# A change to a kernel

A Trainium2 kernel in raw Bass for eight cores. Each change is traced through the code before it is run; then its result is given, and at the end why.

## The reference

~~~python
import jax, jax.numpy as jnp
from jax import lax
import numpy as np
D_MODEL = 1024
BATCH = 8
SEQ = 2048
DEPTH = 1
DEC_BATCH = 128
DEC_SEQ = 8
PAST_LEN = 16384
PAGE_SIZE = 128
D_A = D_MODEL
D_B = D_MODEL
K_A = 3
K_B = 31
PLE_DIM = 256
EPS = 1e-6
LN_EPS = 1e-5
SPLITS = [D_A, 2 * D_A, 3 * D_A, 4 * D_A,
          4 * D_A + D_B, 4 * D_A + 2 * D_B, 4 * D_A + 3 * D_B,
          4 * D_A + 3 * D_B + D_MODEL]
D_IN = 4 * D_A + 3 * D_B + 2 * D_MODEL
kernel_name = "hybrid_shortconv_conformer_conv_decoder_step"
def _rmsnorm(x, g):
    xf = x.astype(jnp.float32)
    y = xf * lax.rsqrt(jnp.mean(xf * xf, axis=-1, keepdims=True) + EPS)
    return (y * g.astype(jnp.float32)).astype(x.dtype)
def _layernorm(x, g, b):
    xf = x.astype(jnp.float32)
    mu = jnp.mean(xf, axis=-1, keepdims=True)
    xc = xf - mu
    var = jnp.mean(xc * xc, axis=-1, keepdims=True)
    y = xc * lax.rsqrt(var + LN_EPS) * g.astype(jnp.float32) + b.astype(jnp.float32)
    return y.astype(x.dtype)
def _causal_dwconv(x_ext, w):
    c = x_ext.shape[-1]
    return lax.conv_general_dilated(
        x_ext, w[:, None, :].astype(x_ext.dtype), window_strides=(1,), padding='VALID',
        dimension_numbers=('NWC', 'WIO', 'NWC'), feature_group_count=c)
def _layer(h, p, buf_a, buf_b, g_mix, w_in, w_conv_a, w_out_a, w_conv_b, b_conv_b,
           ln_g, ln_b, w_out_b, w_o, w_pe, g_ple, w_pg):
    u = _rmsnorm(h, g_mix)
    proj = jnp.einsum('ntd,de->nte', u, w_in)
    a_b, a_c, a_h, a_z, b_v, b_g, b_z, gate_a, gate_b = jnp.split(proj, SPLITS, axis=-1)
    s = a_c * a_h
    ext_a = jnp.concatenate([buf_a.astype(s.dtype), s], axis=1)
    ya = a_b * _causal_dwconv(ext_a, w_conv_a) * jax.nn.silu(a_z)
    ya = jnp.einsum('ntc,cd->ntd', ya, w_out_a)
    new_buf_a = ext_a[:, -(K_A - 1):]
    v = b_v * jax.nn.sigmoid(b_g)
    ext_b = jnp.concatenate([buf_b.astype(v.dtype), v], axis=1)
    c = _causal_dwconv(ext_b, w_conv_b) + b_conv_b
    yb = jax.nn.silu(_layernorm(c, ln_g, ln_b)) * jax.nn.silu(b_z)
    yb = jnp.einsum('ntc,cd->ntd', yb, w_out_b)
    new_buf_b = ext_b[:, -(K_B - 1):]
    m = jax.nn.sigmoid(gate_a) * ya + jax.nn.sigmoid(gate_b) * yb
    h = h + jnp.einsum('ntd,de->nte', m, w_o)
    pe = jnp.einsum('ntp,pd->ntd', p.astype(h.dtype), w_pe)
    pg = jax.nn.sigmoid(jnp.einsum('ntd,de->nte', _rmsnorm(h, g_ple), w_pg))
    h = h + pg * pe
    return h, new_buf_a, new_buf_b
def setup_inputs(seed: int = 0) -> dict:
    key = jax.random.key(seed)
    ks = jax.random.split(key, 24)
    f32 = jnp.float32
    def nrm(k, shape, scale):
        return jax.random.normal(k, shape, f32) * scale
    return {
        "x_prompt": nrm(ks[0], (BATCH, SEQ, D_MODEL), 1.0),
        "x_sample": nrm(ks[1], (DEC_BATCH, DEC_SEQ, D_MODEL), 1.0),
        "state_conv_a": nrm(ks[2], (DEPTH, DEC_BATCH, K_A - 1, D_A), 1.0),
        "state_conv_b": nrm(ks[3], (DEPTH, DEC_BATCH, K_B - 1, D_B), 0.5),
        "p_prompt": nrm(ks[4], (DEPTH, BATCH, SEQ, PLE_DIM), 1.0),
        "p_sample": nrm(ks[5], (DEPTH, DEC_BATCH, DEC_SEQ, PLE_DIM), 1.0),
        "g_mix": 1.0 + nrm(ks[6], (DEPTH, D_MODEL), 0.02),
        "w_in": nrm(ks[7], (DEPTH, D_MODEL, D_IN), D_MODEL ** -0.5),
        "w_conv_a": nrm(ks[8], (DEPTH, K_A, D_A), K_A ** -0.5),
        "w_out_a": nrm(ks[9], (DEPTH, D_A, D_MODEL), D_A ** -0.5),
        "w_conv_b": nrm(ks[10], (DEPTH, K_B, D_B), K_B ** -0.5),
        "b_conv_b": nrm(ks[11], (DEPTH, D_B), 0.02),
        "ln_g": 1.0 + nrm(ks[12], (DEPTH, D_B), 0.02),
        "ln_b": nrm(ks[13], (DEPTH, D_B), 0.02),
        "w_out_b": nrm(ks[14], (DEPTH, D_B, D_MODEL), D_B ** -0.5),
        "w_o": nrm(ks[15], (DEPTH, D_MODEL, D_MODEL), D_MODEL ** -0.5),
        "w_pe": nrm(ks[16], (DEPTH, PLE_DIM, D_MODEL), PLE_DIM ** -0.5),
        "g_ple": 1.0 + nrm(ks[17], (DEPTH, D_MODEL), 0.02),
        "w_pg": nrm(ks[18], (DEPTH, D_MODEL, D_MODEL), D_MODEL ** -0.5),
        "g_final": 1.0 + nrm(ks[19], (D_MODEL,), 0.02),
    }
def reference(x_prompt, x_sample, state_conv_a, state_conv_b, p_prompt, p_sample,
              g_mix, w_in, w_conv_a, w_out_a, w_conv_b, b_conv_b, ln_g, ln_b,
              w_out_b, w_o, w_pe, g_ple, w_pg, g_final):
    n_p = x_prompt.shape[0]
    hp, hs = x_prompt, x_sample
    na_p, nb_p, na_s, nb_s = [], [], [], []
    for i in range(DEPTH):
        lw = (g_mix[i], w_in[i], w_conv_a[i], w_out_a[i], w_conv_b[i], b_conv_b[i],
              ln_g[i], ln_b[i], w_out_b[i], w_o[i], w_pe[i], g_ple[i], w_pg[i])
        za = jnp.zeros((n_p, K_A - 1, D_A), hp.dtype)
        zb = jnp.zeros((n_p, K_B - 1, D_B), hp.dtype)
        hp, ba, bb = _layer(hp, p_prompt[i], za, zb, *lw)
        na_p.append(ba)
        nb_p.append(bb)
        hs, sa, sb = _layer(hs, p_sample[i], state_conv_a[i], state_conv_b[i], *lw)
        na_s.append(sa)
        nb_s.append(sb)
    y_prompt = _rmsnorm(hp, g_final)
    y_sample = _rmsnorm(hs, g_final)
    return (y_prompt, y_sample, jnp.stack(na_p), jnp.stack(nb_p), jnp.stack(na_s), jnp.stack(nb_s))
~~~

## The kernel

This version passes the check below. Parts that the changes do not touch are left out, as marked.

~~~python
import contextlib
import numpy as np
import concourse.bass as bass
import concourse.mybir as mybir
from concourse.bass_utils import run_bass_kernel_spmd
F32 = mybir.dt.float32
BF16 = mybir.dt.bfloat16
AF = mybir.ActivationFunctionType
ALU = mybir.AluOpType
D = 1024
NCH = 8
EPS = 1e-6
# ... lines 13 to 37 left out
class Sched:
# ... lines 39 to 82 left out
    def emit(self, final_wait_eng="sp"):
# ... lines 84 to 94 left out
        with contextlib.ExitStack() as st:
# ... lines 96 to 130 left out
            def _(e):
                run("pe", e)
            @block.scalar
            def _(e):
                run("act", e)
            @block.vector
            def _(e):
                run("dve", e)
            @block.gpsimd
            def _(e):
                run("pool", e)
            @block.sync
            def _(e):
# ... lines 144 to 149 left out
def build_program():
# ... lines 151 to 179 left out
    with contextlib.ExitStack() as st:
# ... lines 181 to 247 left out
        for i in range(2):
            for q in range(8):
                span(f"R{i}_{q}", f"reg", 2 * RP * i, 2 * RP * (i + 1))
                span(f"Rs{i}_{q}", f"reg", 4 * RP + 2 * RS * i, 4 * RP + 2 * RS * (i + 1))
# ... lines 252 to 258 left out
        for k in range(NCH):
# ... lines 260 to 263 left out
            for u in range(2):
                span(f"ya{k}_{u}", f"y{k}", 0, 1)
# ... lines 266 to 268 left out
        for b in BLOCKS:
            w = 2 * b["wb"]
            for i in range(TW // w):
                span(f"tmp{w}_{i}", "tmp", w * i, w * i + w)
# ... lines 273 to 289 left out
        for b in BLOCKS:
            hw = NP * b["wb"] // b["pb"]
            for i in range((NXS * D - XT0) // hw):
                span(f"xt{hw}_{i}", "xsr", 4 * (XT0 + hw * i), 4 * (XT0 + hw * (i + 1)))
            if f"tmp{hw}_0" not in spans:
                for i in range(TW // hw):
                    span(f"tmp{hw}_{i}", "tmp", hw * i, hw * i + hw)
# ... lines 297 to 307 left out
        def kind(a):
            return a.split("_")[0] if a[:3] == "tmp" else a[:3].rstrip("0123456789_")
# ... lines 310 to 314 left out
        def go(S, plan):
# ... lines 316 to 325 left out
            def talloc():
# ... lines 327 to 329 left out
                return tmp[:, w * k:w * k + w], f"tmp{w}_{k}"
# ... lines 331 to 365 left out
            def wdone(n=1):
                t = wst["nd"]
                for _ in range(n):
# ... lines 369 to 390 left out
            def sample_hist(j):
                S.add("pool", lambda e: e.dma_start(
                    out=vts[j % 2][:, :, 0:240], in_=sb_d[128 * j:128 * j + 128, :, :]),
                    writes=[f"vts{j % 2}h"], dma=f"vts{j % 2}")
# ... lines 395 to 453 left out
            def fill(nf):
                for _ in range(nf):
# ... lines 456 to 515 left out
            def do_block(bi, blk):
                wb, pb = blk["wb"], blk["pb"]
                sw = wb - pb
                nb = NP // pb
                U = nb
# ... lines 521 to 552 left out
                def pph(a, u):
                    return a if U == 1 else a[:, u, :].rearrange("p (s n) -> p s n", s=2)
# ... lines 555 to 558 left out
                def s2_proj(j):
                    kv, kg = wcol(4, j), wcol(5, j)
                    for u in range(U):
                        s2_unit(j, u, kv, kg)
                        if u == U - 1:
                            wdone(2)
                        if pend_taps:
                            pend_taps.pop(0)()
                    s2_out(j)
# ... lines 568 to 571 left out
                def s2_ev(j, u, bv, bg):
                    v, vkeep, vn = j % 2, vkeeps[j % 3], f"vkeep{j % 3}_"
# ... lines 574 to 576 left out
                    S.add("dve", lambda e, bv=bv, tg=tg, u=u: e.scalar_tensor_tensor(
                        out=pph(vt[v], u), in0=pcols(two(tg)), scalar=1.0, in1=pcols(pp(bv)),
                        op0=ALU.add, op1=ALU.mult),
                        reads=pres(bv) + [tgr], writes=[f"vt{v}_{u}"])
                    if sw:
                        S.add("dve", lambda e, bv=bv, tg=tg, u=u: e.scalar_tensor_tensor(
                            out=vts[v][:, u, 240:304].rearrange("p (s n) -> p s n", s=2), in0=scols(two(tg)), scalar=1.0,
                            in1=scols(pp(bv)), op0=ALU.add, op1=ALU.mult),
                            reads=pres(bv) + [tgr], writes=[f"vts{v}_{u}"])
# ... lines 586 to 594 left out
                def s2_out(j):
                    v, vkeep, vn = j % 2, vkeeps[j % 3], f"vkeep{j % 3}_"
                    vres = [f"vt{v}_{u}" for u in range(U)]
                    kres = [f"{vn}{u}" for u in range(U)]
# ... lines 599 to 602 left out
                    if not last:
                        S.add("sp", lambda e: e.dma_start(out=vd[bi + 1][j, :, :, 0:HV].rearrange("s p w -> p s w"),
                                                          in_=vt[v][:, :, NP - HV:]),
                              reads=vres, writes=[f"vdh{bi + 1}_{j}_{ph}" for ph in range(2)], dma=f"vdh{v}")
                    kw = 64 if sw else 15
# ... lines 608 to 610 left out
                    if sw:
# ... lines 612 to 614 left out
                        S.add("sp", lambda e: e.dma_start(out=vsd[j].rearrange("s p w -> p s w"), in_=vts[v][:]),
                              reads=[f"vts{v}h"] + [f"vts{v}_{u}" for u in range(U)], writes=[f"vsd{j}"], dma=f"vsd{v}")
                    for q in range(8):
                        ph, s = q // 4, q % 4
                        S.add("sp", lambda e, q=q, ph=ph, s=s: e.dma_start(
                            out=R[v][16 * q:16 * q + 16, 0:RP - s - 1],
                            in_=vd[bi][j, ph, :, :].rearrange("(c g) w -> c (g w)", g=8)[:, s + 1:RP]),
                            reads=[f"vd{j}", f"vdh{bi}_{j}_{ph}"], writes=[f"R{v}_{q}"], dma=f"R{v}")
                    if sw:
                        for q in range(8):
                            ph, s = q // 4, q % 4
                            S.add("sp", lambda e, q=q, ph=ph, s=s: e.dma_start(
                                out=Rs[v][16 * q:16 * q + 16, 0:RS - 16 * s],
                                in_=vsd[j, ph, :, :].rearrange("(c g) w -> c (g w)", g=8)[:, 16 * s:RS]),
                                reads=[f"vsd{j}"], writes=[f"Rs{v}_{q}"], dma=f"Rs{v}")
                    ko = vs_d if sw else vk_d
# ... lines 631 to 633 left out
                def s2_conv(j):
                    v = j % 2
                    kc = wuse("cv", j) % NRING
                    rr = [f"R{v}_{q}" for q in range(8)] + [f"ring{kc}"]
                    if sw:
                        rr += [f"Rs{v}_{q}" for q in range(8)]
                    parts = [(palloc(), NP, WP, 4, R[v], pcols)]
                    if sw:
                        parts.append((palloc(), 64, WS, 64, Rs[v], scols))
                    for b, w, wr, step, src, _ in parts:
                        for r in range(2):
                            for i in range(4):
                                for g in range(4):
                                    wc = ((2 * g + r) * 4 + i) * 32
                                    c0 = wr * (2 * g + r) + step * i
# ... lines 649 to 654 left out
                    def ph(a):
                        return a[:, 0:n].rearrange("p (s n) -> p s n", s=nb)
                    te, ter = talloc()
                    to, tor = talloc()
                    S.alias[ter] = sorted(set(S.alias[ter]) | {ter + "0", ter + "1"})
                    S.alias[tor] = sorted(set(S.alias[tor]) | {tor + "0", tor + "1"})
                    for t in (ter, tor):
                        for i in range(2):
                            S.alias[t + str(i)] = [t] + S.alias[t]
                    for i, (b, w, wr, step, src, cols) in enumerate(parts):
                        out = [ps[:, b + r, 0:w].rearrange("p (s n) -> p s n", s=nb) for r in range(2)]
                        S.add("act", lambda e, out=out, cols=cols: e.activation(
                            out=cols(ph(te)), in_=out[0], func=AF.Identity, scale=vcol(V_MA), bias=vcol(V_BCONV, j)),
                            reads=[f"ps{b}", "vecs"], writes=[ter + str(i)])
                        S.add("act", lambda e, out=out, cols=cols: e.activation(
                            out=cols(ph(to)), in_=out[0], func=AF.Identity, scale=vcol(V_MB), bias=vcol(V_BCONVS, j)),
                            reads=[f"ps{b}", "vecs"], writes=[tor + str(i)])
                        S.add("dve", lambda e, out=out, cols=cols: e.scalar_tensor_tensor(
                            out=cols(ph(cbuf[:, j])), in0=out[1], scalar=vcol(V_MB), in1=cols(ph(te)),
                            op0=ALU.mult, op1=ALU.add),
                            reads=[f"ps{b + 1}", ter + str(i), "vecs"], writes=[f"c{j}_0"])
                        S.add("dve", lambda e, out=out, cols=cols: e.scalar_tensor_tensor(
                            out=cols(ph(to)), in0=out[1], scalar=vcol(V_MA), in1=cols(ph(to)), op0=ALU.mult, op1=ALU.add),
                            reads=[f"ps{b + 1}", tor + str(i), "vecs"], writes=[tor + str(i)])
                    S.add("dve", lambda e: e.stream_shuffle(cbuf[:, j, n:N], to[:, 0:n], SWAP),
                          reads=[tor + str(i) for i in range(len(parts))], writes=[f"c{j}_1"])
                    for p in range(2):
                        pend_sums.append(lambda p=p: s2_sums(j, p))
                def s2_sums(j, p):
                    r0, r1, cres = n * p, n * p + n, [f"c{j}_{p}"]
                    if j == 0:
                        S.add("act", lambda e, r0=r0, r1=r1: e.activation(out=accq[:, r0:r1], in_=cbuf[:, j, r0:r1],
                                                                          func=AF.Square),
                              reads=cres, writes=["accq"])
                        return
                    tq, tqr = talloc()
                    S.add("act", lambda e, tq=tq, r0=r0, r1=r1: e.activation(out=tq[:, 0:n], in_=cbuf[:, j, r0:r1],
                                                                             func=AF.Square),
                          reads=cres, writes=[tqr])
                    S.add("dve", lambda e, r0=r0, r1=r1: e.tensor_tensor(
                        out=accs[:, r0:r1], in0=(cbuf[:, 0, r0:r1] if j == 1 else accs[:, r0:r1]),
                        in1=cbuf[:, j, r0:r1], op=ALU.add),
                        reads=cres + [f"c0_{p}", "accs"], writes=["accs"])
                    S.add("dve", lambda e, tq=tq, r0=r0, r1=r1: e.tensor_tensor(
                        out=accq[:, r0:r1], in0=accq[:, r0:r1], in1=tq[:, 0:n], op=ALU.add),
                        reads=[tqr, "accq"], writes=["accq"])
                def ln_stats():
                    w = N // 4
                    b = palloc()
                    for i, (src, nm) in enumerate(((accs, "accs"), (accq, "accq"))):
                        for g in range(4):
                            S.add("pe", lambda e, i=i, g=g, src=src: e.matmul(
                                ps[32 * g:32 * g + 32, b + i, 0:w], lhsT=onesf[:, 0:32], rhs=src[:, w * g:w * g + w],
                                start=True, stop=True, tile_position=(0, 32 * g), skip_group_check=True),
                                reads=["onesf", nm], writes=[f"ps{b + i}"])
                    lt = tget()
                    tm, tv, ts = lt[0][:, 0:w], lt[0][:, w:2 * w], lt[0][:, 2 * w:4 * w]
                    tmr, tvr, tsr = lt[1][0] + "m", lt[1][0], lt[1][1]
                    S.alias[tmr] = [lt[1][0]] + S.alias[lt[1][0]]
                    S.alias[tvr] = sorted(set(S.alias[tvr]) | {tmr})
                    S.add("act", lambda e: e.activation(out=tm, in_=ps[:, b, 0:w], func=AF.Copy, scale=-1.0 / D),
                          reads=[f"ps{b}"], writes=[tmr])
                    S.add("act", lambda e: e.activation(out=tv, in_=ps[:, b, 0:w], func=AF.Square, scale=1.0 / D),
                          reads=[f"ps{b}"], writes=[tvr])
                    S.add("dve", lambda e: e.scalar_tensor_tensor(out=tv, in0=ps[:, b + 1, 0:w], scalar=1.0 / D, in1=tv,
                                                                  op0=ALU.mult, op1=ALU.subtract),
                          reads=[f"ps{b + 1}", tvr], writes=[tvr])
                    S.add("act", lambda e: e.activation(out=tv, in_=tv, func=AF.Ln, bias=epsb[:, 0:1]),
                          reads=[tvr, "epsb"], writes=[tvr])
                    S.add("act", lambda e: e.activation(out=ts[:, 0:w], in_=tv, func=AF.Exp, scale=-0.5),
                          reads=[tvr], writes=[tsr])
                    S.add("pool", lambda e: e.tensor_tensor(out=ts[:, w:2 * w], in0=tm, in1=ts[:, 0:w], op=ALU.mult),
                          reads=[tmr, tsr], writes=[tsr])
                    S.add("sp", lambda e: e.dma_start(
                        out=lnd[bi].rearrange("q (g w) -> g q w", g=4),
                        in_=ts[0:128:32, 0:2 * w].rearrange("p (q w) -> p q w", q=2)),
                        reads=[tsr], writes=["lnd"], dma="lnw")
                    for u in range(U):
                        for q, (dst, nm) in enumerate(((accs, "rstd"), (accq, "mrs"))):
                            S.add("sp", lambda e, u=u, q=q, dst=dst: e.dma_start(
                                out=rng(dst, u), in_=lnd[bi][q:q + 1, uw * u:uw * u + uw].to_broadcast([128, uw])),
                                reads=["lnd", ("accs", "accq")[q]], writes=[f"{nm}{u}"], dma=f"ln{nm}{u}")
                    tput(lt)
                def s3_chunk(j, mid=None):
                    flush(pend_taps)
                    S.add("pool", lambda e: e.tensor_copy(out=sext[:, :, 0:1], in_=halo_s[:, j, :].unsqueeze(2)),
                          reads=[f"halo_s{j}"], writes=["sexth"])
                    if sw:
                        S.add("pool", lambda e: e.tensor_copy(
                            out=sexts[:, :, 0:16], in_=hista[:, j, :].rearrange("p (s w) -> p s w", s=2)),
                            reads=["hista"], writes=["sextsh"])
                    kh, kc = wcol(2, j), wcol(1, j)
                    for u in range(U):
                        s3_s(u, proj(kh, u), proj(kc, u))
                        if pend_sums:
                            pend_sums.pop(0)()
                    wdone(2)
                    if U == 1 and pend_sums:
                        pend_sums.pop(0)()
                    ts = [s3_taps(j, u) for u in range(U)] if j == NCH - 1 else None
                    if mid:
                        mid()
                    kz, kb = wcol(3, j), wcol(0, j)
                    zs = [s3_z(u, proj(kz, u), proj(kb, u)) for u in range(U)]
                    wdone(2)
                    for u in range(U):
                        if ts is None:
                            pend_taps.append(lambda u=u: s3_gate(j, u, s3_taps(j, u), zs[u]))
                        else:
                            s3_gate(j, u, ts[u], zs[u])
                    pend_taps.append(lambda: s3_keep(j))
                def s3_taps(j, u):
                    wt = [vecs[:, V_WCA + 3 * j + k:V_WCA + 3 * j + k + 1] for k in range(3)]
                    t, r = talloc()
                    t2 = two(t)
                    parts = [("", "h", pcols, sext[:, :, 0:NP], sext[:, :, 1:1 + NP])]
                    if sw:
                        parts.append(("s", "sh", scols, sexts[:, :, 0:64], sexts[:, :, 16:80]))
                    for (q, qh, cols, prev, cur) in parts:
                        rres = [f"sext{q}_{i}" for i in range(U)] + [f"sext{qh}", "vecs"]
                        o, rq = cols(t2), r + q
                        S.add("dve", lambda e, o=o, prev=prev: e.tensor_scalar(
                            out=o, in0=pph(prev, u), scalar1=wt[0], scalar2=None, op0=ALU.mult),
                            reads=rres, writes=[rq])
                        for p in ((0, 1) if U == 1 else (u,)):
                            src = prev[:, 1, :] if p == 0 else cur[:, 0, :]
                            if U == 1:
                                oo = o[:, p, :]
                            else:
                                oo, src = o, src.rearrange("p (s n) -> p s n", s=2)
                            S.add("dve", lambda e, oo=oo, src=src: e.scalar_tensor_tensor(
                                out=oo, in0=src, scalar=wt[1], in1=oo, op0=ALU.mult, op1=ALU.add),
                                reads=rres + [rq], writes=[rq])
                        S.add("dve", lambda e, o=o, cur=cur: e.scalar_tensor_tensor(
                            out=o, in0=pph(cur, u), scalar=wt[2], in1=o, op0=ALU.mult, op1=ALU.add),
                            reads=rres + [rq], writes=[rq])
                    return t2, r
                def s3_gate(j, u, t, z):
                    t2, r = t
                    S.add("dve", lambda e: e.tensor_tensor(
                        out=yaT[:, j, uw * u:uw * u + uw].rearrange("p (s n) -> p s n", s=2), in0=t2,
                        in1=two(z[0]), op=ALU.mult),
                        reads=[r, r + "s", z[1]], writes=[f"ya{j}_{u}", r, r + "s"])
                def s3_keep(j):
                    sres = [f"sext_{u}" for u in range(U)]
                    sk = skeep[:, j, :].rearrange("p (s w) -> p s w", s=2)
                    if not last:
                        S.add("pool", lambda e: e.tensor_copy(out=halo_s[:, j, :].unsqueeze(2), in_=sext[:, :, NP:NP + 1]),
                              reads=sres, writes=[f"halo_s{j}"])
                    else:
                        S.add("pool", lambda e: e.tensor_copy(out=sk[:, :, 0:1], in_=sext[:, :, NP:NP + 1]),
                              reads=sres, writes=[f"skeep{j}"])
                    if sw:
                        S.add("pool", lambda e: e.tensor_copy(out=sk[:, :, 1:17], in_=sexts[:, :, 64:80]),
                              reads=[f"sexts_{u}" for u in range(U)], writes=[f"skeep{j}n"])
                def s3_s(u, bh, bc):
                    th, thr = talloc()
                    S.add("act", lambda e: e.activation(out=two(th), in_=pp(bh), func=AF.Copy),
                          reads=pres(bh), writes=[thr])
                    S.add("dve", lambda e: e.tensor_tensor(out=pph(sext[:, :, 1:1 + NP], u), in0=pcols(pp(bc)),
                                                           in1=pcols(two(th)), op=ALU.mult),
                          reads=pres(bc) + [thr], writes=[f"sext_{u}"])
                    if sw:
                        S.add("dve", lambda e: e.tensor_tensor(out=pph(sexts[:, :, 16:80], u), in0=scols(pp(bc)),
                                                               in1=scols(two(th)), op=ALU.mult),
                              reads=pres(bc) + [thr], writes=[f"sexts_{u}"])
                def s3_z(u, bz, bb):
                    tz, tzr = talloc()
                    S.add("act", lambda e: e.activation(out=two(tz), in_=pp(bz), func=AF.Silu),
                          reads=pres(bz), writes=[tzr])
                    S.add("dve", lambda e: e.tensor_tensor(out=two(tz), in0=pp(bb), in1=two(tz), op=ALU.mult),
                          reads=pres(bb) + [tzr], writes=[tzr])
                    return tz, tzr
                hf = n
                own = [(tmp[:, hf * i:hf * i + 2 * hf], [f"tmp{hf}_{i}", f"tmp{hf}_{i + 1}"], 0)
                       for i in range(0, TW // hf - 1, 2)]
                ext = [(xsa[:, XT0 + hf * i:XT0 + hf * i + 2 * hf], [f"xt{hf}_{i}", f"xt{hf}_{i + 1}"], 1)
                       for i in range(0, (NXS * D - XT0) // hf - 1, 2)]
                pool = ext + own
                pst = dict(ext=True)
                def tget(stay=False):
                    return pool.pop([i for i, t in enumerate(pool) if not (stay and t[2])][0])
                def tput(t):
                    if pst["ext"] or not t[2]:
                        pool.append(t)
                def tu(t, u):
                    return t[0][:, uw * u:uw * u + uw], t[1][u:u + 1] if U == 2 else t[1]
# ... lines 842 to 871 left out
                def g_pair(c0, ja, jb, evac, fill):
# ... lines 873 to 918 left out
                    for s in range(U):
# ... lines 920 to 939 left out
                zs = [(j, u) for j in range(NCH) for u in range(U)]
                def cres(j, u):
                    return [f"c{j}_{u}"] if U == 2 else [f"c{j}_0", f"c{j}_1"]
# ... lines 943 to 957 left out
                def z_part(j, u):
# ... lines 959 to 967 left out
                    if u == U - 1:
# ... lines 969 to 973 left out
                    def fin():
# ... lines 975 to 978 left out
                        if u == U - 1:
# ... lines 980 to 983 left out
                def gate_plain(j):
                    t_ = wuse("in", j, 7)
                    g = tget()
                    for u in range(U):
# ... lines 988 to 993 left out
                def o_part(br, j, u):
                    src, sres = (yaT, "ya") if br == "a" else (cbufb, "yb")
                    keep = br == "a" and j < len(tas)
                    if u == 0:
                        held[br, j] = wuse("o" + br, j)
                        if keep and tan[j][:3] == "acc":
                            S.alias[tan[j]] = [f"{'rstd' if tan[j] == 'accs' else 'mrs'}{i}" for i in range(U)]
                    t_, g = held[br, j], tg[br, j]
                    b = palloc()
                    yield from halves(t_, src, lambda k, c0: [f"{sres}{k}" + (f"_{u}" if br == "a" else "")], u, b)
                    if u == U - 1:
# ... lines 1005 to 1017 left out
                    if u == U - 1:
# ... lines 1019 to 1024 left out
                def step():
                    while fq:
                        try:
                            next(fq[0])
                            return True
                        except StopIteration:
                            fq.pop(0)
                    return False
                def queue(*parts):
                    for p in parts:
                        br, j, *us_ = p
                        for u in us_ or range(U):
                            if u < U:
                                fq.append(z_part(j, u) if br == "z" else o_part(br, j, u))
                def rest():
                    while step():
                        pass
                def use_pairs(*p):
                    pairs[:] = p
                    pair_ctr[0] = 0
                def run_parts(*parts):
                    units = []
                    for p in parts:
                        units += [p] if p[0] == "do" else [(p[0], p[1], u) for u in p[2:] or range(U)]
                    n = sum(p[0] != "do" for p in units)
                    for p in units:
                        if p[0] == "do":
                            p[1]()
                        else:
                            n -= 1
                            use_pairs((3, 1, 0, 2)[n % 4])
                            queue(p)
                            rest()
                def gates(br, c0, ja, jb, *parts):
                    queue(*parts)
                    use_pairs(2, 3)
                    tg[br, ja], tg[br, jb] = g_pair(c0, ja, jb, ev_gate, step)
# ... lines 1062 to 1206 left out
                    S.add("act", lambda e: e.activation(out=Bt[:, 1], in_=Bt[:, 1], func=AF.Copy, scale=rsd[:, c:c + 1]),
                          reads=[f"Bh{sl}1", f"rsd{c}"], writes=[f"Bh{sl}1"])
                    for h in range(2):
                        S.add(("sp", "act")[h], lambda e, h=h, row0=tiles[ti]: e.dma_start(
                            out=y_d[row0:row0 + 128, 512 * h:512 * h + 512], in_=Bt[:, h]),
                            reads=[f"Bh{sl}{h}"], dma=f"yl{h}")
                if bi == 0:
                    xo = [(xn[0], "xn0"), (xn[1], "xn1"), (xb[0], "xb0"), (xb[1], "xb1")]
                    kw = {}
                    def mm(h, c, which=(0, 1)):
                        if c not in kw:
                            kw[c] = (wcol(4, c), wcol(5, c))
                        for i in which:
                            mm8(4 * c + 2 * i, kw[c][i], uT, u_res, h // 2, [h % 2])
                    def sc(i):
                        s1_sc(i, xo[i % 4])
                    def turn(i, b):
                        s1_turn(i, xo[i % 4], b)
                    pump(1)
                    s1_sq(0)
                    pump(1)
                    sc(0)
                    x0load(NXS + 4)
                    fill(20)
                    turn(0, 4)
                    s1_sq(1)
                    sc(1)
                    fill(12)
                    turn(1, 5)
                    s1_sq(2)
                    sc(2)
                    fill(12)
                    turn(2, 6)
                    s1_sq(3)
                    pump(1)
                    s1_sq(4)
                    pump(1)
                    sc(3)
                    sc(4)
                    fill(6)
                    mm(0, 0, [0])
                    turn(3, 4)
                    mm(0, 0, [1])
                    turn(4, 5)
                    for i in range(5, 9):
                        s1_sq(i)
                        pump(1)
                    sc(5)
                    sc(6)
                    mm(1, 0)
                    s2_ev(0, 0, 0, 2)
                    mm(0, 1)
                    turn(5, 1)
                    turn(6, 3)
                    sc(7)
                    sc(8)
                    mm(1, 1)
                    s2_ev(1, 0, 4, 6)
                    mm(2, 0)
                    turn(7, 5)
                    turn(8, 7)
                    mm(2, 1)
                    pump(NRING)
                    sample_hist(0)
                    sample_hist(1)
                    mm(3, 0)
                    wdone(2)
                    s2_ev(0, 1, 0, 2)
                    s2_out(0)
                    mm(3, 1)
                    wdone(2)
                    s2_ev(1, 1, 4, 6)
                    s2_out(1)
                    pair_ctr[0] = 0
                else:
                    s2_proj(0)
                    s2_proj(1)
                s3_chunk(0)
                if sw:
                    sample_hist(2)
# ... lines 1287 to 1300 stand in the diff
                flush(pend_sums)
                gate_plain(1)
                us_make(2)
                g_weights(7, 2, 3)
                pgk = []
                def pg():
                    for _ in range(2):
                        if pgk:
                            pg_mul(pgk.pop(0))
                if not bi:
                    pg_tile(pool.pop())
                    pg_in(0)
                    pg_in(1)
                    pgk.extend(range(NCH))
                use_pairs(1 if U == 2 else 2)
                ln_stats()
                use_pairs(2, 3)
                if U == 1:
                    use_pairs(3)
                queue(("a", 0))
                rest()
                gates("a", 7, 2, 3, ("a", 1))
                g_weights(7, 4, 5)
                pg()
                z_norm(0)
                z_norm(1)
                z_silu(0)
                if U == 2:
                    run_parts(("z", 0), ("a", 2, 0), ("z", 1), ("a", 2, 1))
                else:
                    run_parts(("z", 0), ("a", 2), ("z", 1))
                gates("a", 7, 4, 5, ("a", 3))
                g_weights(7, 6, 7)
                pg()
                if U == 2:
                    run_parts(("z", 2), ("a", 4, 0), ("z", 3))
                else:
                    run_parts(("z", 2), ("z", 3))
                gates("a", 7, 6, 7, *((("a", 4, 1), ("z", 4, 0)) if U == 2 else (("a", 4), )))
                g_weights(8, BORDER[0], BORDER[1])
                pg()
                diff = ("do", lambda: g_weights(8, BORDER[2], BORDER[3]))
                if U == 2:
                    run_parts(("z", 4, 1), ("a", 7, 0), ("z", 5), ("z", 6, 0), diff, ("z", 6, 1), ("a", 7, 1))
                else:
                    run_parts(("z", 4), ("z", 5), ("a", 7), diff, ("z", 6))
                gates("b", 8, BORDER[0], BORDER[1], ("z", 7))
                flush(pend_fin)
                pst["ext"] = False
                pool[:] = [t for t in pool if not t[2]]
                run_parts(("a", 5), ("a", 6))
                pg()
                if not bi:
                    pool.append(pgs_tile[0])
                pre = {}
                xst["cap"] = len(XU) if last else XB
                for i, j in enumerate(BORDER):
                    if i in (0, 2, 4):
                        gates("b", 8, BORDER[i + 2], BORDER[i + 3], ("b", j))
                        if i < 4:
                            g_weights(8, BORDER[i + 4], BORDER[i + 5])
                    else:
                        if i < 5:
                            run_parts(("b", j))
                        else:
                            queue(("b", j))
                            rest()
                    if i == 4:
                        use_pairs(0, 1, 2, 3)
                    if i in (0, 5):
                        xload((XB if last else 0) + 2 + 2 * (i // 4))
                    if i == 1:
                        last_weights("wpe", [0, 1])
                        wpg_load(7)
                    if i == 2:
                        S.add("pool", lambda e, r0=blk["row0"]: e.dma_start(
                            out=pT[:, :, 0:N], in_=pT_d[:, :, r0:r0 + N].rearrange("q p t -> p q t")),
                            writes=["pT"], dma="pT")
                    if i == 3 and nxt:
                        gm = [t for t in pool if f"tmp{hf}_{TW // hf - 2}" not in t[1]][0]
                        pool.remove(gm)
                        gmx.update(ap=gm[0][:, 0:D], res=gm[1])
                        S.add("sp", lambda e: e.dma_start(out=gmx["ap"], in_=gmix_d), writes=gm[1], dma="gmix")
                    for k in {3: (0, 1), 4: (2, 3), 5: (4, 5, 6)}.get(i, ()):
                        wpg_load(k)
                    if i == 6 and nxt:
                        s1_scale(*s1_stats(nxt[0], (xn[0], "xn0")), 0)
                    if i == 7 and nxt:
                        pre[1] = s1_stats(nxt[1], (xn[1], "xn1"))
                        S.add("sp", lambda e: e.dma_start(out=gfin[:], in_=gfin_d), writes=["gfin"], dma="gfin")
                    if bi == 1 and i == 2:
                        S.add("sp", lambda e: e.dma_start(
                            out=hist_d[:, 0:480], in_=sb_d.rearrange("c s w -> c (s w)")), dma="hist")
                    if i == 5 and last:
                        S.add("pool", lambda e: e.drain())
                if nxt:
                    s1_xbar(0, 0)
                s6_Aev(0, *s6_A(0))
                got = s6_A(1)
                s6_B(0)
                s6_Aev(1, *got)
                for t in range(nt):
                    if t == nt - 1:
# ... lines 1404 to 1520 left out
~~~

## The check

Each version is built for the chip and then run in the instruction-level simulator with its race detector on. The run must end, and the outputs must be finite and agree with the reference within bounds. A version can fail by a data race, a semaphore race, a deadlock, NaN or inf, wrong values, a read of memory that it has not written, or a refusal by the build. The simulator fills memory that was never written with NaN and refuses most reads of bytes that still belong to an earlier tile. The race detector takes semaphore waits and drains, with what follows from them, as order. Queue order serves between TensorE's matmuls and transposes, except in the row-tile case below; on another engine it does not order a compute instruction's write after an earlier compute instruction's read, whatever the distance. It also counts as data races, when nothing orders them, two engines on one PSUM bank and 32-partition quadrant, reads included; two matmuls from different row tiles of one tiling mode into one bank and quadrant; and two Pool instructions in which different Q7 cores both read or both write the same 16 partitions, the cores being counted from each operand's start partition. A wait on an engine's compute instruction covers its earlier compute instructions. Most reads of SBUF or PSUM bytes last written under another tensor's name are refused, padding included.

## Change 1, to the kernel above

~~~diff
--- before.py
+++ after.py
@@ -1287,14 +1287,17 @@
                 s3_chunk(1)
                 for j in range(NCH - 2):
                     s2_conv(j)
-                    s2_proj(j + 2)
+                    if j < NCH - 3:
+                        s2_proj(j + 2)
+                        if sw:
+                            sample_hist(j + 3)
+                    if j == NCH - 4:
+                        s2_proj(7)
                     if j == NCH - 3:
                         s2_conv(6)
                     s3_chunk(j + 2, mid=(lambda: s2_conv(7)) if j == NCH - 3 else None)
                     if 2 <= j <= 4:
                         us_make((0, 1, 3)[j - 2])
-                    if sw and j + 3 < NCH:
-                        sample_hist(j + 3)
                 use_pairs(*((1, 2, 3, 0) if U == 2 else (1, 0)))
                 gate_plain(0)
                 flush(pend_taps)
~~~

### Trace

1. The hunk, line by line.
   - `s2_proj(j + 2)` now runs only for `j < NCH - 3`, so j = 0..4 and chunks 2..6.
   - `sample_hist(j + 3)` moves up to sit after it, ahead of `s3_chunk`, and writes `vts[(j + 3) % 2][:, :, 0:240]`.
   - `s2_proj(7)` is added at `j == NCH - 4`. It touches `vt`, `vts`, `R`, `Rs`, the vkeep buffers, `vd`, `vsd`, PSUM pairs and two weight slots.
   - The old `sample_hist` at the loop's end goes. No shape or semaphore name changes.

2. The history loads, with real numbers.
   - At j=0, `s2_proj(2)` reads `vts0h`, filled by `sample_hist(2)` before `s3_chunk(1)`. Then `sample_hist(3)` writes `vts[1]`, whose last reader is `s2_out(1)`.
   - At j=2, `s2_proj(4)` is followed by `sample_hist(5)`, and `s2_proj(5)` at j=3 reads it.
   - At j=4 the order is `s2_proj(6)`, `sample_hist(7)`, `s2_proj(7)`. Slot 1 then holds history 7, and chunk 5's store was issued at j=3.
   - Each history is written before its reader and after the previous reader of its slot. The load and store declare `vts{v}h`, so both hazards are named.

3. Does each projection still happen once? Chunks 0 and 1 come before the loop, 2..6 in it, and 7 at j=4. At j=5 nothing is projected. All eight chunks are covered.

4. What slot does `s2_proj(7)` fill, and who still needs it? `s2_out` has `v, vkeep, vn = j % 2, ...`, so v=1. It issues eight DMAs with `out=R[v][16 * q:16 * q + 16, 0:RP - s - 1]` from `vd[bi][j, ph, ...]` with j=7. `s2_conv` also has `v = j % 2` and passes `R[v]` as the matmul source. The sequence on R is:
   - j=0: conv(0) reads R0; proj(2) fills R0. R1 holds chunk 1.
   - j=3: conv(3) reads R1; proj(5) fills R1. R0 holds chunk 4.
   - j=4: conv(4) reads R0; proj(6) fills R0; proj(7) fills R1, which holds chunk 5 and has not been read.
   - j=5: conv(5) reads R1, now chunk 7. conv(6) reads R0, chunk 6. conv(7), called in `mid`, reads R1, chunk 7.

   Chunk 5's expanded v is overwritten before its only consumer is issued.

5. Could the dependency records save it? `s2_conv(5)` declares `R1_0`..`R1_7` by physical slot, not by chunk. Its matmuls are added after the writes of chunk 7, so they follow the latest writer. Any order the scheduler derives makes them wait for the wrong data. With `sw`, `Rs[1]` goes the same way from `vsd[7]`.

6. Effect on outputs. conv(5) takes its own weights through `wuse("cv", 5)` and applies them to chunk 7's v. The result, with `V_BCONV` for chunk 5, goes into `cbuf[:, 5]`. That is 128 of 1024 channels of c, entirely wrong. `s2_sums(5, p)` also adds them to `accs` and `accq`, so the LayerNorm mean and variance are off for every channel, and yb, m and y follow. The values stay finite, because chunk 7's v is ordinary data of the same scale. The slot was fully written, so no NaN arises here.

7. Is there an earlier stop through the overwrite? Chunk 7's DMA into `R1_0` follows chunk 5's DMA into `R1_0` with no matmul read between them. Both raise semaphore `R1`. The Trainium skill's page on DMA says that two DMAs are unordered without a completion wait and that a shared semaphore's intermediate count can be met by other transfers. If the write-after-write wait is missing, this may be a data race; if it uses the count of q=0 alone, it may be a semaphore race. The lines of `Sched` that decide are left out. Neither failure follows from the printed lines.

8. Other places.
   - Weight slots: `wdone(2)` stays inside `s2_proj`, so uses and releases remain paired. The ring's plan is left out.
   - vkeep: chunk 7 uses index 1, chunk 4 before it; the parts that store it are left out.
   - Deferred taps of `s3_chunk(6)` now wait past conv(5) and conv(6), which take four temporaries, until `flush(pend_taps)` in `s3_chunk(7)`. The count of temporaries is not printed. A lap there would also yield finite wrong values.
   - `sext` is not rewritten before that flush, so its taps read chunk 6.

9. Weighing. The lost chunk 5 in `R[1]` happens in every block on every schedule, while a race on the double write hinges on unseen code. The forecast is finite outputs far from the reference, with a race report as the lesser possibility.

Verdict before the run: it gives wrong values (chance of passing: 2 in 100).

### Result

The version gave wrong values.

~~~text
output 0 (8, 2048, 1024): relative error 7.908e-02 (under 2e-2 is asked for); farthest at (5, 505, 542): -2.0045316219329834 for -2.7299537658691406
output 1 (128, 8, 1024): relative error 7.929e-02 (under 2e-2 is asked for); farthest at (45, 0, 375): -1.9453085660934448 for -2.607814311981201
output 2 (1, 8, 2, 1024): relative error 3.374e-03 (under 2e-2 is asked for); farthest at (0, 7, 1, 519): 1.3132058382034302 for 1.2928574085235596
output 3 (1, 8, 30, 1024): relative error 2.531e-03 (under 2e-2 is asked for); farthest at (0, 1, 21, 213): -1.5925450325012207 for -1.6029326915740967
output 4 (1, 128, 2, 1024): relative error 4.070e-03 (under 2e-2 is asked for); farthest at (0, 95, 0, 641): -3.1159751415252686 for -3.154477596282959
output 5 (1, 128, 30, 1024): relative error 1.687e-03 (under 2e-2 is asked for); farthest at (0, 43, 26, 610): 1.9063576459884644 for 1.894466757774353
~~~

## Trying a fix

Step 4 found it: conv(5) reads chunk 7's v from R[1]. Outputs 0 and 1 fail at 7.908e-02 and 7.929e-02; the state outputs 2 to 5 pass. Issuing s2_conv(5) before the early s2_proj(7) restores read before overwrite and keeps that projection ahead of s3_chunk(6).

~~~diff
--- before.py
+++ after.py
@@ -1287,10 +1287,11 @@
                 s3_chunk(1)
                 for j in range(NCH - 2):
-                    s2_conv(j)
                     if j < NCH - 3:
+                        s2_conv(j)
                         s2_proj(j + 2)
                         if sw:
                             sample_hist(j + 3)
                     if j == NCH - 4:
+                        s2_conv(5)
                         s2_proj(7)
                     if j == NCH - 3:
~~~

Convolutions still run once each, in order 0 to 7, and R[1] and Rs[1] are read before chunk 7 refills them. Four deferred sums pend after conv(5), two after s3_chunk(6), four after conv(6), a peak the original order also reached. Only conv(6) stands between s3_chunk(6) and its taps, so temporaries lap less. The risk is the unprinted weight plan; it already accepted the moved projection and likely follows the order of use. Chance of passing: 88 in 100.

The patched version passed the check.

The run confirms that the order conv(5), then proj(7), is enough for the check; the patched version was not run on a chip. The patch cures the fault. It keeps the early projection and the earlier history loads, and gives up only running `s2_proj(7)` directly after `s2_proj(6)`. That the weight plan follows the order of use was a guess at left-out lines; the pass agrees with it.

## Why change 1 failed

`s2_out` and `s2_conv` both take their slot by `v = j % 2`, so a chunk's convolution has to be issued before the projection two chunks later. Before the change each pass of the loop called `s2_conv(j)` and then `s2_proj(j + 2)`, which kept that order for both slots.

The misplacement is in the program's own order, so a chip would compute the same wrong convolution (not run).

The trace in hindsight. The forecast was right and by the real cause. Step 4 decided it, and step 6 followed it correctly to finite errors.

The result settles step 7's doubt: the two successive writes of `R1_q` with no reader between them drew no race report. The patched version has `s2_conv(5)` between those writes. Step 5's claim that the matmuls follow the latest writer, and step 8's count of temporaries, rested on left-out lines of `Sched` and `talloc`. The message agrees with step 5 and does not isolate step 8. In the patched version the taps of `s3_chunk(6)` wait past `s2_conv(6)` alone, and it passed. The vkeep doubt in step 8 is settled by output 3 and output 5, both within bounds.

To carry over. When a producer call is moved earlier in a software-pipelined loop, list which chunk each `j % 2` slot holds at every consumer call; dependency names by slot order the accesses but cannot tell that the chunk is the wrong one.
